# A change to a kernel

A Trainium2 kernel in raw Bass. Each change is traced through the code before it is run; then its result is given, and at the end why.

## The inputs

From the reference program:

~~~python
D_MODEL = 1024
BATCH = 1
SEQ = 128
DEPTH = 1
DEC_BATCH = 1
DEC_SEQ = 512
PAST_LEN = 128
GRID_W = 64
N_HEADS = 4
D_QK = 64
D_V = 128
ATTN_W = N_HEADS * D_V
CONV_W = D_MODEL - ATTN_W
CONV_K = 3
IN_W = 3 * ATTN_W + 3 * CONV_W
N_GROUPS = 4
EXP_PER_GROUP = 4
N_EXPERTS = N_GROUPS * EXP_PER_GROUP
TOP_K = 2
D_EXPERT = 512
ROPE_BASE = 10000.0
Q_BLOCK = 128
EPS = 1e-6
kernel_name = "hymba_diffattn_shortconv_hiermoe_dit_step"
_drawn_inputs = setup_inputs
def setup_inputs(seed: int = 0) -> dict:
    key = jax.random.key(seed)
    ks = jax.random.split(key, 26)
    def nrm(k, shape, s):
        return jax.random.normal(k, shape, jnp.float32) * s
    D = D_MODEL
    return {
        "x_prompt": nrm(ks[0], (BATCH, SEQ, D), 1.0),
        "x_sample": nrm(ks[1], (DEC_BATCH, DEC_SEQ, D), 1.0),
        "cache_k": nrm(ks[2], (DEC_BATCH, DEPTH, N_HEADS, PAST_LEN, 2 * D_QK), 1.0),
        "cache_v": nrm(ks[3], (DEC_BATCH, DEPTH, N_HEADS, PAST_LEN, D_V), 1.0),
        "c": nrm(ks[4], (DEC_BATCH, D), 1.0),
        "c_ctx": nrm(ks[5], (D,), 1.0),
        "w_mod": nrm(ks[6], (DEPTH, D, 6 * D), 0.5 * D ** -0.5),
        "b_mod": nrm(ks[7], (DEPTH, 6 * D), 0.02),
        "g_pre1": 1.0 + nrm(ks[8], (DEPTH, D), 0.02),
        "g_post1": 1.0 + nrm(ks[9], (DEPTH, D), 0.02),
        "g_pre2": 1.0 + nrm(ks[10], (DEPTH, D), 0.02),
        "g_post2": 1.0 + nrm(ks[11], (DEPTH, D), 0.02),
        "w_in": nrm(ks[12], (DEPTH, D, IN_W), D ** -0.5),
        "conv_w": nrm(ks[13], (DEPTH, CONV_K, CONV_W), CONV_K ** -0.5),
        "lambda_q1": nrm(ks[14], (DEPTH, D_QK), 0.1),
        "lambda_k1": nrm(ks[15], (DEPTH, D_QK), 0.1),
        "lambda_q2": nrm(ks[16], (DEPTH, D_QK), 0.1),
        "lambda_k2": nrm(ks[17], (DEPTH, D_QK), 0.1),
        "subln_g": 1.0 + nrm(ks[18], (DEPTH, D_V), 0.02),
        "w_o": nrm(ks[19], (DEPTH, D, D), D ** -0.5),
        "w_router_group": nrm(ks[20], (DEPTH, D, N_GROUPS), D ** -0.5),
        "w_router_expert": nrm(ks[21], (DEPTH, D, N_EXPERTS), D ** -0.5),
        "w_exp_gate": nrm(ks[22], (DEPTH, N_EXPERTS, D, D_EXPERT), D ** -0.5),
        "w_exp_up": nrm(ks[23], (DEPTH, N_EXPERTS, D, D_EXPERT), D ** -0.5),
        "w_exp_down": nrm(ks[24], (DEPTH, N_EXPERTS, D_EXPERT, D), D_EXPERT ** -0.5),
    }
def setup_inputs(seed=0):
    import zlib
    import numpy as np
    out = dict(_drawn_inputs(seed))
    spreads = {}
    factors = {'g_post2': 23.811, 'lambda_q1': 10.934}
    for name, (base, spread) in spreads.items():
        noise = np.random.default_rng([zlib.crc32(name.encode()), seed]).standard_normal(out[name].shape)
        drawn = base * np.exp(spread * noise) if base else spread * noise
        out[name] = __import__('jax').numpy.asarray(drawn.astype(out[name].dtype))
    for name, factor in factors.items():
        out[name] = (out[name] * factor).astype(out[name].dtype)
    return out
~~~

## The kernel

This version passes the check below. Parts that the changes do not touch are left out, as marked.

~~~python
import itertools
import math
from contextlib import ExitStack
import concourse.bass as bass
from concourse import mybir
F32 = mybir.dt.float32
F32R = mybir.dt.float32r
I32 = mybir.dt.int32
U32 = mybir.dt.uint32
ALU = mybir.AluOpType
ACT = mybir.ActivationFunctionType
AX = mybir.AxisListType.X
P = 128
D = 1024
KC = D // P
L_LAT, L_CTX, L_PAST = 512, 128, 128
TB = (L_LAT + L_CTX) // P
CTX = TB - 1
TOK = TB * P
H, DV, DQ = 4, 128, 64
KEYS = L_PAST + L_LAT
N = 512
NEXP, GROUPS, EPG, FE = 16, 4, 4, 512
EPS = 1e-6
SCALE = 1.0 / math.sqrt(DQ)
LAM_INIT = 0.8 - 0.6 * math.exp(-0.3 * 0)
BIG = 1e30
N_MOD, N_IN, N_O = 6 * D // N, 3, 2
MOD_EARLY = 4
RAW, SPLIT = 4, 8
QUARTER = 2 * N
# ... lines 32 to 38 stand in the diff
EDGE = L_LAT + 2
def build(nc, a):
    w_mod = a["w_mod"].rearrange("l (k p) n -> p (l k) n", p=P)
    w_in = a["w_in"].rearrange("l (k p) n -> p (l k) n", p=P)
    w_o = a["w_o"].rearrange("l (k p) n -> p (l k) n", p=P)
    w_eg = a["w_exp_gate"].rearrange("l e (k p) n -> (l e) p k n", p=P)
    w_eu = a["w_exp_up"].rearrange("l e (k p) n -> (l e) p k n", p=P)
    w_ed = a["w_exp_down"].rearrange("l e (k p) n -> (l e) p k n", p=P)
    mod_d = nc.dram_tensor("mod_rows", [2, 6 * D], F32).ap()
    xs_d = nc.dram_tensor("expert_rows", [XS_TILES * P, D], F32).ap()
    os_d = xs_d
    ctx = ExitStack()
    with ctx:
# ... lines 52 to 55 left out
        raw = sb("raw_ring", [P, RAW, QUARTER])
        spl = sb("split_ring", [P, SPLIT, 2, QUARTER], F32R)
        hs = sb("split_rows", [P, 2, KC * TOK], F32R)
        condz = sb("cond_columns", [P, KC, 32])
        sel = sb("row_sums", [P, 2])
        x = sb("x_rows", [P, TB, D])
        catT_mem = sb("catT_mem", [P, KC * TOK])
        qkv = sb("qkv_mem", [P, 8 * D + 512])
        work = sb("work", [P, 2048])
# ... lines 65 to 70 left out
        iota = sb("iota_consts", [P, 64])
        wr = sb("router_weights", [P, KC, GROUPS + NEXP])
        ps = ctx.enter_context(nc.psum_tensor("ps", [P, 8, N], F32))
        psf = ps[:, :, :].rearrange("p b n -> p (b n)")
        xf = x[:, :, :].rearrange("p b d -> p (b d)")
        hS = hs[:, :, :].rearrange("p c (k t) -> p c k t", k=KC)
        cS = hs[:, :, :].rearrange("p c (b k t) -> p c b k t", b=TB, k=KC)
        catT = catT_mem[:, :].rearrange("p (b k t) -> p b k t", b=TB, k=KC)
        h2 = catT_mem[:, :].rearrange("p (b d) -> p b d", b=TB)
        rope = catT_mem[:, 3584:4096].rearrange("p (b c d) -> p b c d", b=4, c=2)
        ck = catT_mem[:, 3072:3584].rearrange("p (h d) -> p h d", h=H)
        qT = qkv[:, 0:H * TOK].rearrange("p (b h t) -> p b h t", b=TB, h=H)
        kT = qkv[:, 2560:2560 + H * 768].rearrange("p (h t) -> p h t", h=H)
        V = qkv[:, 5632:5632 + 6 * N].rearrange("p (b n) -> p b n", b=6)
# ... lines 85 to 109 left out
        rawl = [sem(f"raw_loaded{i}") for i in range(MOE_RAW)]
        early = [sem(f"early_loaded{i}") for i in range(8)]
        x_in = [sem(f"x_in{b}") for b in range(TB)]
        x_again = [sem(f"x_again{b}") for b in range(TB)]
        S = {n: sem(n) for n in (
            "stage_in rope_in ck_in cv_in wr_in "
            "hi lo cond_rows cond_tr cond_cols sel_ready zero_pads bmod_in hf_lat hf_ctx cat_hi cat_lo xT_lo aT_lo consts rms1 xn_ready "
            "lam_prod lam_mm lam_cp lam_exp "
            "mod_q mod_ev mod_sum mod_row col_mm a1_ready modst0 modst1 modout0 modout1 h_tr h_trc hT_lat hT_ctx "
            "z_mm roped v_done qk_tr qkT conv_mm conv_c conv_u conv_y cache_out "
# ... lines 120 to 126 stand in the diff
            return [(kind, c, r) for r in range(lo, hi)]
        def half(h):
            return quarters("mod", MOD_EARLY + h // 2, 2 * (h % 2), 2 * (h % 2) + 2)
        HALVES = {3: (0, 1), 4: (2,), 5: (3, 4), 6: (5,), 7: (6, 7), 8: (8,), 9: (9, 10), 10: (11,),
                  11: (12, 13), 12: (14,), 13: (15,)}
        SUM_AT = {4: 4, 5: 5, 7: 6, 8: 7, 9: 8, 11: 9, 12: 10, 14: 11}
        SPLITS = {2: quarters("in", 1, 0, 1), 3: quarters("in", 1, 1, 3), 4: quarters("in", 1, 3, 4)}
# ... lines 134 to 137 left out
        for u, item, lo, hi in ((0, ("conv", 1), 0, 2), (1, ("conv", 1), 2, 4), (2, ("conv", 2), 0, 2), (3, ("conv", 2), 2, 3),
# ... lines 139 to 141 left out
            STEP_SPLITS[u] = quarters(*item, lo, hi)
# ... lines 143 to 155 left out
        assert PRE_Q == PRE_S + 4 * (N_MOD - MOD_EARLY) and PRE_Q % RAW == 0
        raw_count, raw_value = [0] * RAW, []
        for q in range(PRE_Q):
            raw_count[q % RAW] += 48 if ring[q][0] == "conv" else 16
            raw_value.append(raw_count[q % RAW])
        def weight(n, k, c, lo=0, hi=N):
            o = (k % 2) * N
            return spl[:, (4 * n + k // 2) % SPLIT, c, o + lo:o + hi]
# ... lines 164 to 166 left out
        bias_early = catT_mem[:, 0:MOD_EARLY * N]
        rows_early = [catT_mem[:, 2048:2560], catT_mem[:, 2560:3072]]
        junk = catT_mem[:, 4096:5120]
        rows_late = [xf[:, 0:512], xf[:, 512:1024]]
        norm_of = {4: "g_post1", 5: "g_post1", 8: "g_pre2", 9: "g_pre2", 10: "g_post2", 11: "g_post2"}
        crow = work[0:39, 0:P]
        def early_slot(j):
            return qkv[:, (j % 8) * D:(j % 8 + 1) * D]
# ... lines 175 to 182 left out
        for c in range(MOD_EARLY, N_MOD):
# ... lines 184 to 198 left out
        CONV = [(g, k) for g in range(12) for k in range(KC)]
        WO = [(i, j, k) for i in range(TB) for j in range(N_O) for k in range(0, KC, 2)]
        Cst = work[:, 0:TOK]
        CU = work[:, 656:656 + TOK + 4]
        CUl, CUc = CU[:, 0:EDGE], CU[:, EDGE:TOK + 4]
        taps = work[:, 0:TOK + 2]
        zero_rows = work[:, 1536:2048]
        def two(ap, o, step):
# ... lines 207 to 213 stand in the diff
            return a * c + b if i is None else i * (2 * a) + (a * c + b)
        def pos(tile, j, r):
            return 12 * tile[1] - 4 + 4 * j + r + (4 if tile[0] is None and tile[1] == 0 else 0)
        def moe_split_slot(tile, j, r):
# ... lines 218 to 240 stand in the diff
        rw = {}
        at = [0]
        def rwork(name, n):
            rw[name] = work[:, 1024 + at[0]:1024 + at[0] + n]
            at[0] += n
# ... lines 246 to 252 stand in the diff
                + [qkv[:, 2048:3072]])
        def yg(b, j):
            return ymem[2 * b + j]
        block = ctx.enter_context(nc.Block())
        @block.sync
        def _(sp):
            for b in range(TB):
                src = a["x_sample"][0, b * P:(b + 1) * P, :] if b < CTX else a["x_prompt"][0, :, :]
                sp.dma_start(x[:, b, :], src).then_inc(x_in[b], 16)
            def early_panel(n):
                c = EARLY[n]
                for r in range(4):
                    j = 4 * n + r
                    if j >= 8:
                        sp.wait_ge(S["mod_q"], j - 7)
                    sp.dma_start(early_slot(j).rearrange("p (k n) -> p k n", k=2),
                                 w_mod[:, 2 * r:2 * r + 2, c * N:(c + 1) * N]).then_inc(early[j % 8], 16)
            def quarter_free(q):
                kind, c, r = ring[q]
                if kind == "mod":
                    sp.wait_ge(S["mod_q"], 4 * c + r + 1)
                else:
                    sp.wait_ge(S["lo"], 4 * place[kind, c] + r + 1)
            def ring_in(q):
                kind, c, r = ring[q]
                k = 2 * r
                if q >= RAW:
                    quarter_free(q - RAW)
                if kind == "conv":
                    for part in range(3):
                        o = 3 * N + part * N + c * P
                        sp.dma_start(raw[:, q % RAW, 0:6 * P].rearrange("p (k a n) -> p k a n", k=2, a=3)[:, :, part, :],
                                     w_in[:, k:k + 2, o:o + P]).then_inc(rawl[q % RAW], 16)
                else:
                    src = {"mod": w_mod, "in": w_in, "o": w_o}[kind]
                    sp.dma_start(raw[:, q % RAW, :].rearrange("p (k n) -> p k n", k=2),
                                 src[:, k:k + 2, c * N:(c + 1) * N]).then_inc(rawl[q % RAW], 16)
            early_panel(0)
            early_panel(1)
            for q in range(RAW):
# ... lines 293 to 295 left out
            for q in range(RAW, PRE_Q):
                ring_in(q)
            def x_back(b):
                src = a["x_sample"][0, b * P:(b + 1) * P, :] if b < CTX else a["x_prompt"][0, :, :]
                sp.dma_start(x[:, b, :], src).then_inc(x_again[b], 16)
            def row_in(out, v, c, done):
                sp.dma_start(out[:, c, :], mod_d[c:c + 1, v * D:(v + 1) * D].broadcast_to([P, D])).then_inc(done, 16)
            sp.wait_ge(S["modout0"], 16 * (N_MOD - MOD_EARLY) // 2)
            sp.wait_ge(S["modout1"], 16 * (N_MOD - MOD_EARLY) // 2)
            x_back(3)
            x_back(CTX)
            sp.wait_ge(S["conv_y"], 8)
            sp.wait_ge(S["zeroed"], 32 * XS_TILES)
            for c in range(2):
                row_in(gate1, 2, c, S["gate1_in"])
            sp.wait_ge(S["lo"], PRE_S)
            for c in range(2):
                row_in(scale2, 4, c, S["scale2_in"])
            for c in range(2):
                row_in(shift2, 3, c, S["shift2_in"])
            sp.wait_ge(S["pv_mm"], LAST + 1)
            sp.wait_ge(S["o_tr"], TB)
            for b in range(3):
                x_back(b)
            def expert_quarters(tile, j, src, e):
                for r in range(4):
                    out = moe_raw(tile, j, r)
                    n = pos(tile, j, r)
# ... lines 324 to 329 stand in the diff
                    rows = slice(2 * r, 2 * r + 2)
                    if src is w_ed:
                        rows = slice(r, r + 1)
                    else:
                        out = out.rearrange("p (k n) -> p k n", k=2)
                    sp.dma_start(out, src[e, :, rows, :].rearrange("a p k n -> p (a k) n")
                                 ).then_inc(moe_sem(tile, j, r), 16)
            def rows_in(tile):
                p = tile[1] % 2
                sp.wait_ge(S["xs_tr"], lin(tile, 1, -1))
                at = lin(tile, P, 0)
                src = xs_d[at:at + P, :] if tile[0] is None else xs_d[bass.ds(at, P), :]
                sp.dma_start(xtile[p], src).then_inc(S[f"xs_in{p}"], 16)
            def expert_of(tile):
                if tile[0] is None:
                    return slice(tile[1], tile[1] + 1)
                e = sp.value_load(steer[0:1, bass.ds(lin(tile, 1, 0), 1)], min_val=0, max_val=NEXP - 1)
                return bass.ds(e, 1)
            def tile_in(tile):
                rows_in((tile[0], tile[1] + 1))
                e = expert_of(tile)
                expert_quarters(tile, 0, w_eg, e)
# ... lines 352 to 370 stand in the diff
            pool.memset(tri[:, :], 1.0).then_inc(S["pool_chain"], 1)
            pool.memset(bias_early, 0.0).then_inc(S["zero_pads"], 1)
            pool.memset(condz[:, :, :], 0.0).then_inc(S["zero_pads"], 1)
            pool.memset(ones[:, :], 1.0).then_inc(S["consts"], 1)
            pool.memset(epsc, EPS).then_inc(S["consts"], 1)
            pool.memset(col(181), 0.0).then_inc(S["os_out0"], 16)
            pool.memset(col(182), 0.0).then_inc(S["os_out1"], 16)
            pool.wait_ge(S["pool_chain"], 2)
            pool.affine_select(out=ident[:, :], in_=ident[:, :], compare_op=ALU.not_equal, fill=1.0, base=0,
                               pattern=[[-1, P]], channel_multiplier=1).then_inc(S["consts"], 1)
            pool.affine_select(out=tri[:, :], in_=tri[:, :], compare_op=ALU.is_gt, fill=0.0, base=0,
                               pattern=[[1, P]], channel_multiplier=-1).then_inc(S["consts"], 1)
            pool.iota(iota[:, 0:16], pattern=[[1, 16]], base=0, channel_multiplier=0,
                      allow_small_or_imprecise_dtypes=True).then_inc(S["consts"], 1)
# ... lines 385 to 394 left out
                    pool.dma_start(grow, a[norm_of[c]][:, (c % 2) * N:(c % 2 + 1) * N].broadcast_to([2, N])).then_inc(S[f"modst{c % 2}"], 16)
            pool.wait_ge(S["h_tr"], KC)
            stage_mod(MOD_EARLY)
            stage_mod(MOD_EARLY + 1)
            for c in range(MOD_EARLY, N_MOD):
                pool.wait_ge(S["mod_row"], c - MOD_EARLY + 1)
# ... lines 401 to 406 stand in the diff
            pool.wait_ge(S["roped"], 2 * TB)
            pool.wait_ge(S["qk_tr"], 2 * TB)
            pool.wait_ge(S["cache_out"], 32)
            pool.memset(zero_rows, 0.0).then_inc(S["zero_src"], 1)
            pool.wait_ge(S["zero_src"], 1)
            for t in range(XS_TILES):
                for j in range(2):
                    pool.dma_start(xs_d[t * P:(t + 1) * P, j * 512:(j + 1) * 512], zero_rows).then_inc(S["zeroed"], 16)
            pool.wait_ge(S["zeroed"], 32 * XS_TILES)
            pool.wait_ge(S["slots"], 1)
            for b in range(TB):
                for j in range(2):
                    pool.indirect_dma_start(out=xs_d[:, :], out_offset=bass.IndirectOffsetOnAxis(ap=idx[:, j, b:b + 1], axis=0),
                                            in_=h2[:, b, :], in_offset=None).then_inc(S["scattered"], 16)
            pool.wait_ge(S["steer_ready"], 1)
# ... lines 422 to 424 left out
            pool.tensor_tensor(col(180), epsc, epsc, ALU.add).then_inc(S["pool_chain"], 1)
# ... lines 426 to 432 left out
        def _(act):
            n_chain = [0]
            def link(ins):
                n_chain[0] += 1
                ins.then_inc(S["act_chain"], 1)
                act.wait_ge(S["act_chain"], n_chain[0])
            act.dma_start(work[0:8, 0:P], a["c"].rearrange("b (k p) -> (b k) p", p=P)).then_inc(S["stage_in"], 16)
            act.dma_start(work[8:16, 0:P], a["c_ctx"].rearrange("(k p) -> k p", p=P)).then_inc(S["stage_in"], 16)
            act.dma_start(work[16:24, 0:P], a["g_pre1"].rearrange("l (k p) -> (l k) p", p=P)).then_inc(S["stage_in"], 16)
            act.dma_start(work[24:36, 0:P], a["conv_w"].rearrange("l t (c p) -> (l t c) p", p=P)).then_inc(S["stage_in"], 16)
            act.dma_start(work[36:37, 0:P], a["subln_g"]).then_inc(S["stage_in"], 16)
            for r, pair in enumerate((("lambda_q1", "lambda_q2"), ("lambda_k1", "lambda_k2"))):
                for s, name in enumerate(pair):
                    act.dma_start(work[37 + r:38 + r, s * DQ:(s + 1) * DQ], a[name]).then_inc(S["stage_in"], 16)
# ... lines 447 to 449 left out
            nc.scalar.activation(work[0:16, 0:P], work[0:16, 0:P], ACT.Silu).then_inc(S["cond_rows"], 1)
            def split_hi(item):
# ... lines 452 to 455 left out
                act.wait_ge(rawl[q % RAW], raw_value[q])
# ... lines 457 to 462 left out
                nc.scalar.copy(spl[:, (4 * n + r) % SPLIT, 0, 0:m], raw[:, q % RAW, 0:m]).then_inc(S["hi"], 1)
# ... lines 464 to 468 left out
            def hf_rows(k):
                return work[:, TOK * (k % 2):TOK * (k % 2 + 1)]
# ... lines 471 to 488 left out
            for k in range(4, KC):
                h_chunk(k)
            def mod_rows_out(c):
                act.wait_ge(S["mod_q"], 4 * (c + 1))
# ... lines 493 to 507 left out
            for g in range(3, 3 * TB):
# ... lines 509 to 515 left out
                elif g == 5:
                    q_out(2)
                    q_out(3)
                elif g == 6:
                    q_out(4)
                elif 7 <= g <= 12:
# ... lines 522 to 559 left out
            def heads_out(i):
                act.wait_ge(S["o_tr"], i + 1)
                b = BLOCKS[i]
                nc.scalar.activation(h2[:, b, 0:N], pt_ps[:, 0:N], ACT.Identity, scale=subg).then_inc(S["o_cat"], 1)
# ... lines 564 to 572 left out
            def cat_hi(i):
# ... lines 574 to 576 left out
                nc.scalar.copy(hs[:, 0, b * D:(b + 1) * D], h2[:, b, :]).then_inc(S["cat_hi"], 1)
            def mixer_square(i):
# ... lines 579 to 582 left out
                if i < 2:
                    nc.scalar.copy(h2[:, b, :], psf[:, banks:banks + D]).then_inc(S["wo_ev"], 1)
# ... lines 585 to 592 left out
            def h2T_out(i):
                act.wait_ge(S["h2_tr"], i + 1)
                if i >= 1:
                    act.wait_ge(S["lg_mm"], i)
# ... lines 597 to 652 left out
                        act.wait_ge(S[("u_mm", "dn_mm", "g_mm")[j]], lin(tile, 4, (-3, -7, 1)[j] + r))
# ... lines 654 to 656 left out
            act.wait_ge(S["oh_ready"], 1)
# ... lines 658 to 660 left out
            def xT_hi(tile):
                act.wait_ge(S["xs_tr"], lin(tile, 1, 1))
# ... lines 663 to 667 left out
            def out_rows(tile):
# ... lines 669 to 671 left out
                act.wait_ge(S[f"os_out{p}"], 16 * (c // 2) + 16 if i is None else 16 * i + (16 * (c // 2) + 16))
# ... lines 673 to 680 left out
                    act.wait_ge(S["act_a"], lin(tile, 1, 0))
# ... lines 682 to 691 left out
            act.wait_ge(S["steer_ready"], 1)
# ... lines 693 to 696 left out
            later = act.value_load(steer[0:1, 30:31], min_val=NEXP // 2 - 1, max_val=MAX_PAIRS - 1)
# ... lines 698 to 715 left out
        def _(dve):
            n_chain = [0]
            def link(ins):
                n_chain[0] += 1
                ins.then_inc(S["dve_chain"], 1)
                dve.wait_ge(S["dve_chain"], n_chain[0])
            tt, ts, stt = nc.vector.tensor_tensor, nc.vector.tensor_scalar, nc.vector.scalar_tensor_tensor
# ... lines 723 to 726 left out
            nc.vector.tensor_copy(condz[:, :, 0:2].rearrange("p k c -> p c k"),
                                  ps[:, 7, 0:2 * KC].rearrange("p (c k) -> p c k", c=2)).then_inc(S["cond_cols"], 1)
# ... lines 729 to 733 left out
            for b in range(TB):
                ts(x[:, b, :], x[:, b, :], rstd[:, b:b + 1], None, ALU.mult).then_inc(S["xn_ready"], 1)
# ... lines 736 to 738 left out
            def split_lo(item):
# ... lines 740 to 744 left out
                tt(spl[:, slot, 1, 0:m], raw[:, rslot, 0:m], spl[:, slot, 0, 0:m].bitcast(F32), ALU.subtract).then_inc(S["lo"], 1)
            def mod_rows_out(n):
                c = EARLY[n]
                dve.wait_ge(S["mod_q"], 4 * (n + 1))
                if n >= 2:
                    dve.wait_ge(S["col_mm"], n - 1)
                tt(rows_early[n % 2], ps[:, 4 + n % 2, :], bias_early[:, c * N:(c + 1) * N], ALU.add).then_inc(S["mod_ev"], 1)
            def mod_columns(f):
# ... lines 753 to 759 left out
                ts(col(183), epsc, 1.0, None, ALU.mult).then_inc(S["a1_ready"], 1)
            def hf_rows(k):
                return work[:, TOK * (k % 2):TOK * (k % 2 + 1)]
            def h_ctx(k):
# ... lines 764 to 767 left out
                ts(hf_rows(k)[:, L_LAT:TOK], ps[:, 2, o:o + P], A1[:, 1, k:k + 1], B1[:, 1, k:k + 1],
                   ALU.mult, ALU.add).then_inc(S["hf_ctx"], 1)
# ... lines 770 to 800 left out
            def rope_rows(g):
# ... lines 802 to 826 left out
                tt(qr(g), t1, t2, ALU.add).then_inc(S["roped"], 1)
            def mod_row(c):
# ... lines 829 to 834 left out
                if c in norm_of:
                    link(tt(row, src, brow, ALU.add))
                    one = 1.0 if c in (8, 9) else 0.0
                    stt(row, row, one, grow, ALU.add, ALU.mult).then_inc(S["mod_row"], 1)
                else:
                    tt(row, src, brow, ALU.add).then_inc(S["mod_row"], 1)
# ... lines 841 to 866 left out
            def combine(u):
# ... lines 868 to 873 left out
                stt(p, e2_mem[:, 0:nk], t, p, ALU.mult, ALU.add).then_inc(S["p_ready"], 1)
# ... lines 875 to 880 left out
            def conv_taps(cb):
                dve.wait_ge(S["conv_u"], 2 * cb + 2)
                n = TOK + 2
                link(ts(taps, CU[:, 0:n], convw[:, 0, cb:cb + 1], None, ALU.mult))
                link(stt(taps, CU[:, 1:n + 1], convw[:, 1, cb:cb + 1], taps, ALU.mult, ALU.add))
                link(stt(taps, CU[:, 2:n + 2], convw[:, 2, cb:cb + 1], taps, ALU.mult, ALU.add))
            def conv_out(cb):
# ... lines 888 to 890 left out
                tt(catT[:, 3:5, H + cb, :], ps[:, CONV_BANK + 1, 0:HIGH].rearrange("p (b t) -> p b t", b=2),
                   two(work, LOW, P + 2), ALU.mult).then_inc(S["conv_y"], 1)
            def block_var(i):
                dve.wait_ge(S["o_evac"], H * (i + 1))
                s1 = sm[:, H * i:H * (i + 1), 0]
                link(stt(em, s1, EPS, s1, ALU.mult, ALU.mult))
                stt(vv, oss[:, H * i:H * (i + 1)], 1.0 / DV, em, ALU.mult, ALU.add).then_inc(S["o_var"], 1)
# ... lines 898 to 901 left out
            def cat_lo(i):
                b = BLOCKS[i]
                dve.wait_ge(S["cat_hi"], i + 1)
                tt(hs[:, 1, b * D:(b + 1) * D], h2[:, b, :], hs[:, 0, b * D:(b + 1) * D].bitcast(F32), ALU.subtract).then_inc(S["cat_lo"], 1)
            def mixer_add(i):
# ... lines 907 to 909 left out
                rows = h2[:, b, :] if i < 2 else psf[:, banks:banks + D]
# ... lines 911 to 914 left out
                link(stt(h2[:, b, :], rows, rs2[:, b:b + 1], gate1[:, c, :], ALU.mult, ALU.mult))
                tt(x[:, b, :], x[:, b, :], h2[:, b, :], ALU.add).then_inc(S["x2s"], 1)
            def second_norm(i):
# ... lines 918 to 923 left out
                link(stt(h2[:, b, :], x[:, b, :], rs3[:, b:b + 1], scale2[:, c, :], ALU.mult, ALU.mult))
                tt(h2[:, b, :], h2[:, b, :], shift2[:, c, :], ALU.add).then_inc(S["h2s"], 1)
            maxes(0)
            combine(0)
            for u in range(LAST + 1):
# ... lines 929 to 931 left out
                elif u < 12 and u % 3 == 2:
# ... lines 933 to 947 left out
                elif u == 15:
                    second_norm(0)
                elif u == 16:
                    cat_lo(3)
                elif u == 17:
                    mixer_add(1)
                elif u == 18:
# ... lines 955 to 962 left out
            def split_lo_moe(tile, j):
                for r in range(4):
                    dve.wait_ge(S["hi"], moe_lo(tile, j, r))
                    slot = moe_split_slot(tile, j, r)
                    tt(spl[:, slot, 1, :], moe_raw(tile, j, r), spl[:, slot, 0, :].bitcast(F32), ALU.subtract).then_inc(S["lo"], 1)
            split_lo_moe((None, 0), 0)
            dve.wait_ge(S["lg_mm"], TB)
            dve.wait_ge(S["consts"], 5)
            link(nc.vector.tensor_copy(logit[:, :, :], ps[:, 5, 0:TB * 20].rearrange("p (b n) -> p b n", b=TB)))
            v3 = lambda name, b=TB: rw[name].rearrange("p (b n) -> p b n", b=b)
            bcast = lambda ap, n: ap.rearrange("p (b o) -> p b o", o=1).broadcast_to([P, TB, n])
            G, E16 = logit[:, :, 0:GROUPS], logit[:, :, GROUPS:]
            link(ts(rw["io8"], iota[:, 0:16], -1.0, 16.0, ALU.mult, ALU.add))
            link(ts(rw["e128"], iota[:, 0:16], float(P), None, ALU.mult))
            def first_max(out, vals, m, n):
                io = rw["io8"][:, 0:n].rearrange("p (o n) -> p o n", o=1).broadcast_to([P, TB, n])
                link(nc.vector.reduce_max(m, vals, axis=AX))
                link(tt(out, vals, bcast(m, n), ALU.is_equal))
                link(tt(out, out, io, ALU.mult))
                link(nc.vector.reduce_max(rw["f"], out, axis=AX))
                link(tt(out, out, bcast(rw["f"], n), ALU.is_equal))
            first_max(v3("oh"), G, rw["gm"], GROUPS)
            link(tt(v3("dg"), G, bcast(rw["gm"], GROUPS), ALU.subtract))
            oh4 = rw["oh"].rearrange("p (b g o) -> p b g o", b=TB, o=1).broadcast_to([P, TB, GROUPS, EPG])
            v4 = lambda ap: ap.rearrange("p b (g e) -> p b g e", g=GROUPS)
            link(tt(v4(v3("E")), v4(E16), oh4, ALU.mult))
            link(ts(v4(v3("t80")), oh4, -1.0, BIG, ALU.add, ALU.mult))
            link(tt(v3("E"), v3("E"), v3("t80"), ALU.add))
            first_max(v3("o1"), v3("E"), rw["m1"], NEXP)
            link(stt(v3("E"), v3("o1"), -4 * BIG, v3("E"), ALU.mult, ALU.add))
            first_max(v3("o2"), v3("E"), rw["m2"], NEXP)
            link(tt(v3("A"), v3("o1"), v3("o2"), ALU.add))
            tt(rw["d2"], rw["m2"], rw["m1"], ALU.subtract).then_inc(S["oh_ready"], 1)
            dve.wait_ge(S["exp0"], len(UNITS) + 2)
            link(nc.vector.reduce_sum(rw["sg"], v3("eg"), axis=AX))
            link(nc.vector.reciprocal(rw["ps"], rw["sg"]))
            link(ts(rw["m1"], rw["e2"], 1.0, None, ALU.add))
            link(nc.vector.reciprocal(rw["m2"], rw["m1"]))
            link(tt(gate[:, 0, :], rw["m2"], rw["ps"], ALU.mult))
# ... lines 1002 to 1007 stand in the diff
                link(stt(rw["nt"], cntp, float(P * j), rw["nt"], ALU.is_gt, ALU.add))
            link(nc.vector.tensor_tensor_scan(rw["st"], ones[:, 0:16], rw["nt"], 0.0, ALU.mult, ALU.add))
            link(tt(rw["b2"], rw["st"], rw["nt"], ALU.subtract))
            link(ts(rw["b2"], rw["b2"], float(NEXP - 1), float(P), ALU.add, ALU.mult))
            for j, o in enumerate(("o1", "o2")):
                for out, w in (("r", v3("R")), ("bA", rw["e128"].rearrange("p (o n) -> p o n", o=1).broadcast_to([P, TB, 16])),
                               ("bB", rw["b2"].rearrange("p (o n) -> p o n", o=1).broadcast_to([P, TB, 16]))):
                    link(tt(v3("t80"), v3(o), w, ALU.mult))
                    link(nc.vector.reduce_sum(rw[out], v3("t80"), axis=AX))
                link(tt(rw["bB"], rw["bB"], rw["bA"], ALU.subtract))
                link(stt(rw["bB"], rw["r"], float(P), rw["bB"], ALU.is_ge, ALU.mult))
                link(tt(rw["bA"], rw["bA"], rw["bB"], ALU.add))
                link(tt(rw["r"], rw["r"], rw["bA"], ALU.add))
                link(nc.vector.tensor_copy(idx[:, j, :], rw["r"]))
            dve.wait_ge(S["h2s"], TB)
            nc.vector.tensor_copy(rw["np"], rw["gm"][:, 0:1]).then_inc(S["slots"], 1)
            cmp = rw["cmp"][0:1, :].rearrange("p (t e) -> p t e", t=10)
            link(tt(cmp, rw["st"][0:1, :].rearrange("p (o e) -> p o e", o=1).broadcast_to([1, 10, 16]),
                    iota[0:1, 0:10].rearrange("p (t o) -> p t o", o=1).broadcast_to([1, 10, 16]), ALU.is_le))
            link(nc.vector.reduce_sum(rw["tt"][0:1, 0:10], cmp, axis=AX))
            link(ts(rw["tt"][0:1, 0:10], rw["tt"][0:1, 0:10], float(NEXP - 1), None, ALU.min))
            link(nc.vector.memset(steer[:, :], 0))
            link(nc.vector.tensor_copy(steer[0:1, 16:26], rw["tt"][0:1, 0:10]))
            link(nc.vector.tensor_copy(steer[0:1, 0:16], iota[0:1, 0:16]))
            link(ts(rw["tile"][0:1, 0:5], iota[0:1, 0:5], 2.0, None, ALU.mult))
            link(tt(rw["tile"][0:1, 8:13], rw["st"][0:1, 15:16].broadcast_to([1, 5]), rw["tile"][0:1, 0:5], ALU.is_gt))
            link(nc.vector.reduce_sum(rw["np"][0:1, :], rw["tile"][0:1, 8:13], axis=AX))
            link(ts(rw["np"][0:1, :], rw["np"][0:1, :], float(NEXP // 2), None, ALU.add))
            link(nc.vector.tensor_copy(steer[0:1, 31:32], rw["np"][0:1, :]))
            link(ts(steer[0:1, 30:31], rw["np"][0:1, :], -1.0, None, ALU.add))
            nc.vector.tensor_copy(rw["np"], rw["gm"][:, 0:1]).then_inc(S["steer_ready"], 1)
# ... lines 1039 to 1046 left out
            def gated(tile):
                dve.wait_ge(S["sil"], lin(tile, 1, 1))
                dve.wait_ge(S["u_mm"], lin(tile, 4, 4))
                if tile[0] is not None or tile[1] > 0:
                    dve.wait_ge(S["a_tr"], lin(tile, 1, 0))
                tt(act_rows, ps[:, 1, :], sil, ALU.mult).then_inc(S["act_a"], 1)
            def expert_tile(tile):
                split_lo_moe(tile, 0)
                aT_lo((tile[0], tile[1] - 1))
                split_lo_moe(tile, 1)
# ... lines 1057 to 1065 stand in the diff
            later = dve.value_load(steer[0:1, 30:31], min_val=NEXP // 2 - 1, max_val=MAX_PAIRS - 1)
            with dve.Fori(0, later) as i:
                expert_tile((i, 2))
                expert_tile((i, 3))
            split_lo_moe((later, 2), 0)
            aT_lo((later, 1))
            dve.wait_ge(S["gate2_in"], 32)
            for b in range(TB):
                dve.wait_ge(gathered[b], 32)
                link(ts(yg(b, 1), yg(b, 1), gate[:, 1, b:b + 1], None, ALU.mult))
                stt(yg(b, 0), yg(b, 0), gate[:, 0, b:b + 1], yg(b, 1), ALU.mult, ALU.add).then_inc(S["ysq"], 1)
            for b in range(TB):
# ... lines 1078 to 1080 left out
                link(stt(yg(b, 0), yg(b, 0), rs4[:, b:b + 1], gate2[:, c, :], ALU.mult, ALU.mult))
                tt(yg(b, 1), yg(b, 0), x[:, b, :], ALU.add).then_inc(S["yout"], 1)
        @block.tensor
        def _(pe):
            mm = nc.tensor.matmul
            def part_ready(n, k):
                if k % 2 == 0:
                    pe.wait_ge(S["lo"], 4 * n + k // 2 + 1)
            PASSES = ((0, 0), (0, 1), (1, 0))
            def mod_early(n):
                if n >= 2:
                    pe.wait_ge(S["a1_ready"], 1)
                for k in range(KC):
# ... lines 1094 to 1097 left out
                    ins = mm(ps[g:g + 32, 4 + n % 2, :], condz[:, k, :], early_slot(j)[:, (k % 2) * N:(k % 2 + 1) * N],
                             start=(k < 4), stop=(k >= 4))
                    if k % 2:
                        ins.then_inc(S["mod_q"], 1)
            def mod_cols(n):
                pe.wait_ge(S["mod_ev"], n + 1)
                for j in range(4):
                    ins = mm(ps[:, 4 + n % 2, 2 * j:2 * j + 2], rows_early[n % 2][:, j * P:(j + 1) * P], sel[:, :], start=True, stop=True)
                ins.then_inc(S["col_mm"], 1)
            def mod_half(h):
                c, s = MOD_EARLY + h // 2, h % 2
                if s == 0:
                    if c == MOD_EARLY:
                        pe.wait_ge(S["hf_ctx"], KC)
                    elif c == MOD_EARLY + 1:
                        pe.wait_ge(S["roped"], 1)
                    elif c >= MOD_EARLY + 2:
                        pe.wait_ge(S["mod_row"], c - MOD_EARLY - 1)
                for j in range(4):
                    k = 4 * s + j
                    q = at_ring["mod", c, k // 2]
                    if k % 2 == 0:
                        pe.wait_ge(rawl[q % RAW], raw_value[q])
                    ins = mm(ps[32 * j:32 * j + 32, mod_bank(c), :], condz[:, k, :], raw[:, q % RAW, (k % 2) * N:(k % 2 + 1) * N],
                             start=(s == 0), stop=(s == 1))
                    if k % 2:
                        ins.then_inc(S["mod_q"], 1)
            def mod_sums(c):
                pe.wait_ge(S["mod_ev"], c + 1)
                mm(ps[0:2, mod_bank(c), :], sel[:, :], rows_late[c % 2], start=True, stop=True).then_inc(S["mod_sum"], 1)
# ... lines 1128 to 1142 left out
            def z_first(k):
# ... lines 1144 to 1146 left out
                for g, bank in enumerate((3, 6, 7)):
                    for s, m in PASSES:
                        ins = mm(ps[:, bank, :], hS[:, s, k, g * P:(g + 1) * P], weight(n, k, m),
                                 start=(k == 0 and s + m == 0), stop=(k == KC - 1 and s == 1))
                    if k == KC - 1:
# ... lines 1152 to 1156 left out
            mm(ps[:, 6, 0:1], ones[0:DQ, :], lamp[0:DQ, :], start=True, stop=True)
            mm(ps[:, 3, 0:1], ones[DQ:P, :], lamp[DQ:P, :], start=True, stop=True).then_inc(S["lam_mm"], 1)
# ... lines 1159 to 1235 left out
            def conv_chunk(g, k):
# ... lines 1237 to 1243 left out
                for s, m in PASSES:
                    w = conv_weight(n, k, s, part)
                    ends = dict(start=(k == 0 and s + m == 0), stop=(k == KC - 1 and s == 1))
                    mm(ps[:, CONV_BANK, 0:LOW], w, hS[:, m, k, 0:LOW], **ends)
                    ins = mm(ps[:, CONV_BANK + 1, 0:HIGH], w, hS[:, m, k, LOW:TOK], **ends)
                if k == KC - 1:
                    ins.then_inc(S["conv_mm"], 1)
            def wo_chunk(i, j, k):
# ... lines 1252 to 1256 left out
                pe.wait_ge(S["lo"], 4 * place["o", j] + k // 2 + 1)
                for kk in (k, k + 1):
                    for s, m in PASSES:
                        ins = mm(ps[:, banks + j, :], cS[:, s, b, kk, :], weight(place["o", j], kk, m),
                                 start=(kk == 0 and s + m == 0), stop=(kk == KC - 1 and s == 1))
                if j == 1 and k == KC - 2:
                    ins.then_inc(S["wo_mm"], 1)
            def scores(u):
# ... lines 1265 to 1269 left out
                else:
                    pe.wait_ge(S["mod_row"], N_MOD - MOD_EARLY)
                qa, qb = qT[0:DQ, b, h, :], qT[DQ:P, b, h, :]
                ka, kb = kT[0:DQ, h, :], kT[DQ:P, h, :]
                if b < CTX:
                    mm(psf[:, 0:512], qa, ka[:, 0:512], start=True, stop=True)
                    mm(psf[:, 1024:1536], qb, kb[:, 0:512], start=True, stop=True)
                    mm(psf[:, 512:640], qa, ka[:, 512:640], start=True, stop=True).then_inc(S["s_mm"], 1)
                    mm(psf[:, 1536:1664], qb, kb[:, 512:640], start=True, stop=True).then_inc(S["s_mm"], 1)
                else:
                    mm(psf[:, 0:P], qa, ka[:, KEYS:KEYS + P], start=True, stop=True).then_inc(S["s_mm"], 1)
                    mm(psf[:, 1024:1024 + P], qb, kb[:, KEYS:KEYS + P], start=True, stop=True).then_inc(S["s_mm"], 1)
# ... lines 1282 to 1291 left out
            def pv(u):
# ... lines 1293 to 1295 left out
                for j in range(nb):
                    kb = j if BLOCKS[i] < CTX else 5
                    ins = mm(o_ps, pt_mem[:, j * P:(j + 1) * P], V[:, kb, h * P:(h + 1) * P], start=(j == 0), stop=(j == nb - 1))
# ... lines 1299 to 1315 left out
            for u in range(LAST + 1):
# ... lines 1317 to 1321 left out
                elif u >= 12:
# ... lines 1323 to 1328 left out
                elif u == 11:
# ... lines 1330 to 1332 left out
            def router(i):
                b = BLOCKS[i]
                pe.wait_ge(S["h2s"], i + 1)
                if i >= 1:
                    pe.wait_ge(S["h2T_ev"], i)
                for k in range(KC):
                    ins = nc.tensor.transpose(psf[:, 3072 + k * P:3072 + (k + 1) * P], h2[:, b, k * P:(k + 1) * P], ident[:, :])
                ins.then_inc(S["h2_tr"], 1)
                pe.wait_ge(S["h2T_ev"], i + 1)
                for k in range(KC):
                    ins = mm(ps[:, 5, b * 20:(b + 1) * 20], h2T[:, k * P:(k + 1) * P], wr[:, k, :], start=(k == 0), stop=(k == KC - 1))
                ins.then_inc(S["lg_mm"], 1)
# ... lines 1345 to 1356 left out
            pe.wait_ge(S["oh_ready"], 1)
            A = rw["A"].rearrange("p (b n) -> p b n", b=TB)
            for b in range(TB):
                for j in range(b):
                    mm(ps[:, 4, b * 16:(b + 1) * 16], ones[:, :], A[:, j, :], start=(j == 0), stop=False)
                mm(ps[:, 4, b * 16:(b + 1) * 16], tri[:, :], A[:, b, :], start=(b == 0), stop=True)
            for j in range(TB):
                ins = mm(ps[:, 4, 80:96], ones[:, :], A[:, j, :], start=(j == 0), stop=(j == TB - 1))
            ins.then_inc(S["cum_mm"], 1)
# ... lines 1366 to 1372 stand in the diff
            def gate_up(tile):
                pe.wait_ge(S["xT_lo"], lin(tile, 2, 2))
                for j in range(2):
                    for k in range(KC):
                        if k % 2 == 0:
                            pe.wait_ge(S["lo"], moe_lo(tile, j, k // 2))
                        slot = moe_split_slot(tile, j, k // 2)
                        for s, m in PASSES:
                            ins = mm(ps[:, j, :], xS[:, s, k, :], spl[:, slot, m, (k % 2) * N:(k % 2 + 1) * N],
                                     start=(k == 0 and s + m == 0), stop=(k == KC - 1 and s == 1))
                        if k % 2:
                            ins.then_inc(S[("g_mm", "u_mm")[j]], 1)
            def a_transposes(tile):
                pe.wait_ge(S["act_a"], lin(tile, 1, 1))
                for k in range(4):
                    ins = nc.tensor.transpose(ps[:, 4, k * P:(k + 1) * P], act_rows[:, k * P:(k + 1) * P], ident[:, :])
                ins.then_inc(S["a_tr"], 1)
            def down(tile, turn, j):
                pe.wait_ge(S["aT_lo"], lin(tile, 1, 1))
                if tile[0] is not None or tile[1] > 0:
                    pe.wait_ge(S["o_act"], lin(tile, 1, 0))
                for k in range(4):
                    pe.wait_ge(S["lo"], moe_lo(turn, j, k))
                    for half in range(2):
                        for s, m in PASSES:
                            ins = mm(ps[:, 5 + half, :], aS[:, s, k, :], spl[:, moe_split_slot(turn, j, k), m, half * N:(half + 1) * N],
                                     start=(k == 0 and s + m == 0), stop=(k == 3 and s == 1))
                    ins.then_inc(S["dn_mm"], 1)
            def expert_tile(tile):
                gate_up(tile)
# ... lines 1403 to 1410 stand in the diff
            expert_tile((None, 1))
            later = pe.value_load(steer[0:1, 30:31], min_val=NEXP // 2 - 1, max_val=MAX_PAIRS - 1)
            with pe.Fori(0, later) as i:
                expert_tile((i, 2))
                expert_tile((i, 3))
            down((later, 1), (later, 2), 0)
_INS = ["x_prompt", "x_sample", "cache_k", "cache_v", "c", "c_ctx", "w_mod", "b_mod", "g_pre1", "g_post1", "g_pre2",
# ... lines 1418 to 1421 left out
def rope_tables():
    import numpy as np
    t = np.arange(L_LAT)
    inv = (np.float32(10000.0) ** (-np.arange(16, dtype=np.float32) / np.float32(16))).astype(np.float32)
    ar = (t // 64).astype(np.float32)[:, None] * inv
    ac = (t % 64).astype(np.float32)[:, None] * inv
    ang = np.concatenate([ar, ar, ac, ac], -1)
    sign = np.concatenate([-np.ones(16), np.ones(16)] * 2).astype(np.float32)
    return np.stack([np.cos(ang), np.sin(ang) * sign]).astype(np.float32)
def kernel(**inputs):
    import numpy as np
# ... lines 1433 to 1436 left out
    for name in _INS:
        v = np.ascontiguousarray(inputs[name])
# ... lines 1439 to 1447 left out
~~~

## The check

Each version is built for the chip and then run in the instruction-level simulator with its race detector on. The run must end, and the outputs must be finite and agree with the reference within bounds. A version can fail by a data race, a semaphore race, a deadlock, NaN or inf, wrong values, a read of memory that it has not written, or a refusal by the build. The simulator fills memory that was never written with NaN and refuses most reads of bytes that still belong to an earlier tile.

## Change 1, to the kernel above

~~~diff
--- before.py
+++ after.py
@@ -32,7 +32,7 @@
 MAX_TILES = NEXP + (2 * TOK - 1) // P
 MAX_PAIRS = (MAX_TILES + 1) // 2
 XS_TILES = 2 * MAX_PAIRS + 1
-MOE_RAW = 8
+MOE_RAW = 12
 EARLY = (0, 2, 1, 3)
 BLOCKS = (3, CTX, 0, 1, 2)
 LOW, HIGH = 3 * P, 2 * P
@@ -120,7 +120,7 @@
             "s_mm neg_max exp0 exp1 p_ready p_tr pt_act pv_mm o_evac o_var o_root o_norm o_tr o_cat "
             "gate1_in scale2_in shift2_in gate2_in "
             "wo_mm wo_ev x2s rt2s rt3s h2s h2_tr h2T_ev lg_mm "
-            "oh_ready cum_mm slots steer_ready zero_src zeroed scattered "
+            "count_in first_oh oh_ready cum_mm slots steer_ready zero_src zeroed scattered "
             "xs_in0 xs_in1 xs_tr xT_act g_mm u_mm sil act_a a_tr aT_ev dn_mm o_act os_out0 os_out1 "
             "ysq yrt yout y_dma dve_chain act_chain pool_chain").split()}
         def quarters(kind, c, lo=0, hi=4):
@@ -207,7 +207,7 @@
             return ap[:, o:o + 2 * step].rearrange("p (b t) -> p b t", b=2)[:, :, 0:P]
         gate1 = work[:, 0:2048].rearrange("p (c d) -> p c d", c=2)
         scale2, shift2 = raw[:, 0:2, :], raw[:, 2:4, :]
-        gate2 = qkv[:, 0:2048].rearrange("p (c d) -> p c d", c=2)
+        gate2 = qkv[:, 4096:6144].rearrange("p (c d) -> p c d", c=2)
         h2T = qkv[:, 6144:7168]
         def lin(tile, a, b):
             i, c = tile
@@ -218,23 +218,30 @@
             return (PRE_S + pos(tile, j, r)) % SPLIT
         def moe_raw(tile, j, r):
             n = pos(tile, j, r) % MOE_RAW
-            return qkv[:, 2048 + 1024 * n:3072 + 1024 * n] if n < 4 else raw[:, n - 4, :]
+            if n < 4:
+                return qkv[:, 2048 + 1024 * n:3072 + 1024 * n]
+            if n < 8:
+                return raw[:, n - 4, :]
+            o = (0, 1024, 6144, 7168)[n - 8]
+            return qkv[:, o:o + 1024]
         def moe_sem(tile, j, r):
             n = pos(tile, j, r) % MOE_RAW
-            return rawl[RAW + n] if n < 4 else rawl[n - 4]
+            return rawl[n - 4] if 4 <= n < 8 else rawl[RAW + (n if n < 4 else n - 4)]
         def moe_lo(tile, j, r):
             n = PRE_S + pos(tile, j, r) + 1
             return n if tile[0] is None else tile[0] * 24 + n
         def moe_loaded(tile, j, r):
             n = pos(tile, j, r)
-            v = (raw_count[n % MOE_RAW - 4] if n % MOE_RAW >= 4 else 0) + 16 * (n // MOE_RAW + 1)
-            return v if tile[0] is None else tile[0] * 48 + v
+            v = (raw_count[n % MOE_RAW - 4] if 4 <= n % MOE_RAW < 8 else 0) + 16 * (n // MOE_RAW + 1)
+            return v if tile[0] is None else tile[0] * 32 + v
         xtile = [catT_mem[:, 0:1024], catT_mem[:, 1024:2048]]
         ostage = [catT_mem[:, 2048:3072], catT_mem[:, 3072:4096]]
-        act_rows = catT_mem[:, 4608:5120]
+        act_rows = qkv[:, 8192:8704]
         xS = hs[:, :, 0:1024].rearrange("p c (k t) -> p c k t", k=KC)
         aS = hs[:, :, 1024:1536].rearrange("p c (k t) -> p c k t", k=4)
         sil = work[:, 1024:1536]
+        oneh = work[:, 0:640].rearrange("p (b s) -> p b s", b=TB)
+        count = condz[:, :, :].rearrange("p k c -> p (k c)")[:, 0:P]
         gathered = [sem(f"gathered{b}") for b in range(TB)]
         def qr(g):
             return work[:, 1024 + 512 * (g % 2):1536 + 512 * (g % 2)]
@@ -246,7 +253,7 @@
         for name, n in (("gm", 5), ("eq", 20), ("oh", 20), ("dg", 20), ("eg", 20), ("sg", 5), ("ps", 5), ("E", 80),
                         ("o1", 80), ("o2", 80), ("m1", 5), ("m2", 5), ("d2", 5), ("e2", 5), ("t80", 80), ("f", 5),
                         ("A", 80), ("R", 80), ("nt", 16), ("st", 16), ("b2", 16), ("r", 5), ("bA", 5), ("bB", 5),
-                        ("tt", 16), ("cmp", 160), ("tile", 16), ("np", 1), ("io8", 16), ("e128", 16)):
+                        ("tt", 16), ("cmp", 160), ("tile", 16), ("v", 5), ("np", 1), ("io8", 16), ("e128", 16)):
             rwork(name, n)
         assert at[0] <= 1024
         ymem = ([raw[:, n, :] for n in range(RAW)] + [catT_mem[:, n * D:(n + 1) * D] for n in range(TB)]
@@ -324,6 +331,8 @@
                     if tile[0] is None and n < MOE_RAW:
                         if n == 4:
                             sp.wait_ge(S["h2s"], TB)
+                        elif n == 10:
+                            sp.wait_ge(S["lg_mm"], TB)
                     else:
                         v = PRE_S + n - MOE_RAW + 1
                         sp.wait_ge(S["lo"], v if tile[0] is None else tile[0] * 24 + v)
@@ -352,19 +361,23 @@
                 expert_quarters(tile, 1, w_eu, e)
                 expert_quarters(tile, 2, w_ed, expert_of((tile[0], tile[1] - 1)))
             expert_quarters((None, 0), 0, w_eg, slice(0, 1))
-            for c in range(2):
-                row_in(gate2, 5, c, S["gate2_in"])
             expert_quarters((None, 0), 1, w_eu, slice(0, 1))
+            expert_quarters((None, 1), 0, w_eg, slice(1, 2))
+            expert_quarters((None, 1), 1, w_eu, slice(1, 2))
             sp.wait_ge(S["scattered"], 16 * 2 * TB)
-            sp.dma_start(xtile[0], xs_d[0:P, :]).then_inc(S["xs_in0"], 16)
+            sp.wait_ge(S["xs_tr"], 1)
             sp.dma_start(xtile[1], xs_d[P:2 * P, :]).then_inc(S["xs_in1"], 16)
-            tile_in((None, 1))
+            sp.dma_start(xtile[0], xs_d[2 * P:3 * P, :]).then_inc(S["xs_in0"], 16)
+            expert_quarters((None, 1), 2, w_ed, slice(0, 1))
             sp.wait_ge(S["steer_ready"], 1)
             later = sp.value_load(steer[0:1, 30:31], min_val=NEXP // 2 - 1, max_val=MAX_PAIRS - 1)
             with sp.Fori(0, later) as i:
                 tile_in((i, 2))
                 tile_in((i, 3))
             expert_quarters((later, 2), 0, w_ed, expert_of((later, 1)))
+            sp.wait_ge(S["lo"], moe_lo((later, 1), 1, 3))
+            for c in range(2):
+                row_in(gate2, 5, c, S["gate2_in"])
         @block.gpsimd
         def _(pool):
             pool.memset(ident[:, :], 0.0).then_inc(S["pool_chain"], 1)
@@ -401,6 +414,9 @@
                 pool.dma_start(mod_d[:, c * N:(c + 1) * N], mod_mem(c)[2]).then_inc(S[f"modout{c % 2}"], 16)
                 if c + 2 < N_MOD:
                     stage_mod(c + 2)
+            pool.wait_ge(S["mod_q"], 4 * N_MOD)
+            pool.iota(count, pattern=[[1, P]], base=1, channel_multiplier=0,
+                      allow_small_or_imprecise_dtypes=True).then_inc(S["count_in"], 1)
             with nc.allow_non_contiguous_dma(reason="router columns"):
                 pool.dma_start(wr[:, :, 0:GROUPS], a["w_router_group"].rearrange("l (k p) n -> p (l k) n", p=P)).then_inc(S["wr_in"], 16)
                 pool.dma_start(wr[:, :, GROUPS:], a["w_router_expert"].rearrange("l (k p) n -> p (l k) n", p=P)).then_inc(S["wr_in"], 16)
@@ -1002,6 +1018,11 @@
             link(tt(gate[:, 1, :], gate[:, 0, :], rw["e2"], ALU.mult))
             dve.wait_ge(S["cum_mm"], 1)
             link(nc.vector.tensor_copy(v3("R"), ps[:, 4, 0:TB * 16].rearrange("p (b n) -> p b n", b=TB)))
+            dve.wait_ge(S["count_in"], 1)
+            link(stt(rw["v"], v3("R")[:, :, 0], 1.0, v3("A")[:, :, 0], ALU.add, ALU.mult))
+            for b in range(TB):
+                ins = ts(oneh[:, b, :], count, rw["v"][:, b:b + 1], None, ALU.is_equal)
+            ins.then_inc(S["first_oh"], 1)
             cntp = ps[:, 4, 80:96]
             link(ts(rw["nt"], cntp, float(P), None, ALU.is_gt))
             for j in range(2, 5):
@@ -1057,9 +1078,9 @@
                 split_lo_moe(tile, 2)
                 gated(tile)
                 xT_lo((tile[0], tile[1] + 1))
-            split_lo_moe((None, 0), 1)
             dve.wait_ge(S["steer_ready"], 1)
             xT_lo((None, 0))
+            split_lo_moe((None, 0), 1)
             gated((None, 0))
             xT_lo((None, 1))
             expert_tile((None, 1))
@@ -1366,7 +1387,8 @@
             def x_transposes(tile):
                 p = tile[1] % 2
                 i, c = tile
-                pe.wait_ge(S[f"xs_in{p}"], 16 * (c // 2) + 16 if i is None else 16 * i + (16 * (c // 2) + 16))
+                n = 16 * ((c + 1) // 2)
+                pe.wait_ge(S[f"xs_in{p}"], n if i is None else 16 * i + n)
                 for k in range(KC):
                     ins = nc.tensor.transpose(ps[:, 2 + k // 4, (k % 4) * P:(k % 4 + 1) * P], xtile[p][:, k * P:(k + 1) * P], ident[:, :])
                 ins.then_inc(S["xs_tr"], 1)
@@ -1403,8 +1425,14 @@
                 x_transposes((tile[0], tile[1] + 1))
                 down((tile[0], tile[1] - 1), tile, 2)
                 a_transposes(tile)
+            pe.wait_ge(S["h2s"], TB)
+            pe.wait_ge(S["first_oh"], 1)
+            for k in range(KC):
+                for b in range(TB):
+                    ins = mm(ps[:, 2 + k // 4, (k % 4) * P:(k % 4 + 1) * P], h2[:, b, k * P:(k + 1) * P], oneh[:, b, :],
+                             start=(b == 0), stop=(b == TB - 1))
+            ins.then_inc(S["xs_tr"], 1)
             pe.wait_ge(S["steer_ready"], 1)
-            x_transposes((None, 0))
             gate_up((None, 0))
             x_transposes((None, 1))
             a_transposes((None, 0))
~~~

### Trace

1. Hunks in order.
 - `MOE_RAW = 12`: ring depth, and the length of `rawl`.
 - `count_in`, `first_oh` are new semaphores.
 - `gate2` moves to `qkv[:, 4096:6144]`.
 - `moe_raw`/`moe_sem`/`moe_loaded` get a third slot class, in `qkv` at 0, 1024, 6144, 7168. `act_rows` moves to `qkv[:, 8192:8704]`. `oneh` is `work[:, 0:640]`; `count` lies in `condz`.
 - A 5-wide `v` joins the router scratch.
 - SP: a `lg_mm` wait at n == 10; tile 1's gate and up panels are loaded early; the tile 0 row load is gone; tile 2 rows load directly; `gate2` loads at the end.
 - Pool: `iota` into `count`.
 - DVE: `v`, `oneh`, `first_oh`; `split_lo_moe((None, 0), 1)` is moved.
 - PE: a new `xs_in` formula; 40 matmuls into banks 2 and 3 replace tile 0's transposes.

2. Ring positions. `pos` gives tile (None,0): j=0 → 0..3, j=1 → 4..7. Tile (None,1): 8..11, 12..15, 16..19. Tile (i,2): 20..31, (i,3): 32..43. One loop trip advances 24 = 2·12, so a slot is static and is filled twice a trip, 32 increments. `tile[0] * 32 + v` fits.

3. Semaphores per slot. Slots 4..7 use `rawl[0..3]`, slots 0..3 use `rawl[4..7]`, slots 8..11 use `RAW + n - 4` = `rawl[8..11]`; twelve exist and none is shared. Slot 8: n=8 waits 16; n=20 waits 16·(20//12+1)=32; n=32 waits 48; trip i=1, n=20 waits 64. Slot 4: n=4 waits raw_count+16, n=16 raw_count+32. The counts follow the loads.

4. Slot reuse. For n ≥ 12 the producer waits `PRE_S + n - MOE_RAW + 1`: n=12 waits for lo of quarter 0, n=20 for quarter 8, n=43 for quarter 31. `split_lo_moe` waits `hi` before lo, so both readers are finished. No overwrite of live raw data.

5. First fill of the new slots. Could n=8,9 (`qkv` 0:2048) hit live qT? SP has already passed `pv_mm >= LAST + 1`, after which scores are finished; the old `gate2` was written there from the same point on. n=10 at 6144:7168 is exactly `h2T`; its last reader is the router matmul, and `sp.wait_ge(S["lg_mm"], TB)` stands before it. n=11 at 7168:8192 holds V, whose readers are covered by `pv_mm`. The cache output DMA might read qT, kT or V: Pool waits `cache_out` 32 before zeroing, and SP waits `zeroed`, so that is ordered also. Aliases in lines 85 to 109 are not printed.

6. Does the `lg_mm` wait deadlock? The router needs h2s, h2T and wr, none issued by SP after this point; the x reloads and gate rows come earlier. DVE does quarters 0..3 before its own `lg_mm` wait, and those were loaded first. It closes.

7. `act_rows` at 8192:8704: the row ends at 8·1024+512 = 8704, in bounds. V block 5 was there. The write in `gated` waits `u_mm`, hence lo, hence SP loads made after `pv_mm` and `zeroed`. The move matters, because the old place was h2 block 4, which the scatter may still be reading when tile 0 now runs.

8. Other h2 storage in danger while the scatter runs: `xtile` (blocks 0, 1) and `ostage` (blocks 2, 3). SP waits `scattered` 160 and `xs_tr` 1 before either `xtile` load, so both the scatter and the PE gather have finished reading. `ostage` gets tile 0's output only after `down`, which PE runs behind `gate_up((None, 1))`, which needs `xT_lo` 4, `xs_tr` 2 and `xs_in1` 16; that last is issued after `scattered`. The same chain orders the output DMA into `os_d = xs_d` rows 0..127 behind the scatter's writes.

9. `xs_in` arithmetic. n = 16·((c+1)//2). Tile 1: xs_in1 ≥ 16, first load. Tile (0,2): xs_in0 ≥ 16, the direct load of rows 256..383. Tile (0,3): xs_in1 ≥ 32, from `rows_in` behind xs_tr ≥ 2. Tile (0,4): xs_in0 ≥ 32, loaded behind xs_tr ≥ 3. Trip i=1, tile (1,2): 16+16 = 32, the same load; (1,4): 48. All exact. Total `xs_tr` still counts one per tile, since the gather increments it once.

10. The gather's values. `tri[p,t]` is 1 for t > p, so R is an exclusive rank. v = (R+1)·A is rank+1 for expert 0's tokens and 0 otherwise; `count` runs 1..128, so column r is one for rank r. Rank ≥ 128 matches nothing; in the index arithmetic such rows get the bB offset. Expert 0 with r < 128 has destination r, so columns equal tile 0's rows. The product `h2.T @ oneh` is [features, slots], the layout of the transposes; empty slots become zero, as zeroed rows gave. Every element of `oneh` is written.

11. PSUM. In bank 2, groups k=0..3 run one after another, each finished at b=4 before the next `start`. The Trainium skill's page on PSUM says `first_mm` clears bits and not data across the bank, so finished columns stay. Banks 2 and 3 may still be read by mixers, but PE waits `h2s` TB, which comes after every mixer read. Meanwhile DVE reads `cntp` in bank 4: a different bank. `xT_lo` 2 and then `gate_up` precede the next write of banks 2 and 3.

12. `count` in `condz`: mod_early adds 4·4 = 16, sixteen halves add 2 each = 32, total 48 = `4 * N_MOD`. Pool waits for all readers before `iota`; DVE waits `count_in` 1. 128 of 256 columns are used. fp32 iota is already used by this kernel.

13. DVE neighbours. R is linked, v is linked before use as a pointer scalar, both start at partition 0. The five `oneh` writes are independent; the increment is on the last. Is that enough for the first four? The PSUM page states VectorE's queue is strict FIFO, and the VectorE page describes the next op starting once the pipe drains, so the last completes last. `work[0:640]` held `gate1`, last read by DVE's mixer adds before h2s. Scratch total is 893 ≤ 1024, above column 1024, so no overlap with `oneh`.

14. `sil` overlaps router scratch at `work` 1024:1536. PE's `steer_ready` wait still stands before `gate_up((None, 0))`, so `sil` cannot be written early.

15. Moved split. DVE now does xT_lo(0) before lo of quarters 4..7. ACT's xT_hi needs `xs_tr` 1, which PE gives after `first_oh`, without lo of 4..7. SP's n=16..19 wait for those lo, and tile 0's up product waits for them; no cycle. ACT's exact order (lines 693 to 696) is not printed, but its hi work does not need those lo values.

16. `gate2` at the end: slots 2 and 3 are last used at pos 14 and 15 of the last tile, which as (later,1), j=1, r=3 is exactly the lo waited for. The final 20..23 go to slots 8..11, away from it. `ymem` ends at `qkv` 3072, also apart. DVE waits `gate2_in` 32.

17. Weighing. No fault was found. The riskiest access is early tile 0 work beside the running scatter over h2; `sp.wait_ge(S["scattered"], 16 * 2 * TB)` with `xs_tr` 1, and the moved `act_rows`, close it. The remaining risk is an unprinted alias of `qkv` or `work`. The version is expected to pass.

Verdict before the run: it passes the check (chance of passing: 85 in 100).

### Result

The version passed the check. It also gave the right result on a Trainium2 chip.

## Why change 1 passed

A near version failed with a data race:

~~~text
RaceCondition: Single-core race (core 0)
WRITE(catT_mem) without proper synchronization with prior op READ(catT_mem) that updates scattered to 160, but this WRITE only waited on scattered >= 0. The prior op is SDMA packets on SWDGE queue 0 (qPoolDynamic) engines 0,1,2,3,4,5,6,7,8,9,10,11,12,13,14,15 (#91 on engine 0).
Prior Instruction I-750 :  PL DMACopy out=[dt.float32@expert_rows_set:[[1024, 3456], [1, 1024]]] in=[dt.float32@catT_mem_set+4096:[[5120, 128], [1, 1024]], dt.uint32@slot_index_set+9:[[10, 128], [1, 1]], R[Pool_last_index_748]] queue=qPoolDynamic mode=Copy oob_is_err=True cce_op=AluOpType.bypass single_packet=False ant_dge_precooked=False  update:S[scattered]+=16
[cut]
~~~

From that version to this one:

~~~diff
--- before.py
+++ after.py
@@ -208,5 +208,5 @@
         gate1 = work[:, 0:2048].rearrange("p (c d) -> p c d", c=2)
         scale2, shift2 = raw[:, 0:2, :], raw[:, 2:4, :]
-        gate2 = qkv[:, 0:2048].rearrange("p (c d) -> p c d", c=2)
+        gate2 = qkv[:, 4096:6144].rearrange("p (c d) -> p c d", c=2)
         h2T = qkv[:, 6144:7168]
         def lin(tile, a, b):
@@ -237,5 +237,5 @@
         xtile = [catT_mem[:, 0:1024], catT_mem[:, 1024:2048]]
         ostage = [catT_mem[:, 2048:3072], catT_mem[:, 3072:4096]]
-        act_rows = catT_mem[:, 4608:5120]
+        act_rows = qkv[:, 8192:8704]
         xS = hs[:, :, 0:1024].rearrange("p c (k t) -> p c k t", k=KC)
         aS = hs[:, :, 1024:1536].rearrange("p c (k t) -> p c k t", k=4)
@@ -376,5 +376,5 @@
                 tile_in((i, 3))
             expert_quarters((later, 2), 0, w_ed, expert_of((later, 1)))
-            sp.wait_ge(S["lo"], moe_lo((later, 1), 0, 3))
+            sp.wait_ge(S["lo"], moe_lo((later, 1), 1, 3))
             for c in range(2):
                 row_in(gate2, 5, c, S["gate2_in"])
~~~

The easiest place to break is tile 0's first compute write into the memory that holds `h2`. In the kernel before the change, `act_rows` also lay at `catT_mem[:, 4608:5120]`. It was safe there because tile 0 began with `x_transposes((None, 0))`, which waits for `xs_in0`, and SP issued that load after `sp.wait_ge(S["scattered"], 16 * 2 * TB)`.

Now tile 0 comes from `h2` and `oneh` by matmul, so `gated((None, 0))` has no chain to `scattered`. The Pool scatters may still be reading `h2`.

The near version kept the old place. Its message names a read of `catT_mem_set+4096`, 1024 wide, with `slot_index_set+9`: block 4, j=1, the last scatter, columns 4096 to 5119. Old `act_rows` lies inside that range. The message cuts off the writer, so `gated((None, 0))` is likely, not named; it "only waited on scattered >= 0".

The line that keeps it right is `act_rows = qkv[:, 8192:8704]`, which held V block 5, whose readers SP waits out with `pv_mm` and `zeroed` before loading tile 0's weights. Two other reuses of the memory of `h2`, `xtile` and `ostage`, stay behind `scattered`.

The deciding rule, from the message: a write over bytes an earlier DMA reads must be ordered behind that DMA, here by a wait on that DMA's semaphore. The Trainium skill's DMA page likewise names the completion semaphore as the author's ordering.

The trace in hindsight. The forecast was right. Step 7 decided it: it named old `act_rows` as `h2` block 4, still read by the scatter, and step 8 closed `xtile` and `ostage` behind `scattered` 160.

Step 13 is false in "the next op starting once the pipe drains": the Trainium skill's VectorE page adds that a next op that is not held starts earlier, and the second to fifth `oneh` writes keep the same start quadrants. Its FIFO ground and conclusion stand.

Step 15's claim about ACT's hi work rests on left-out lines; the printed ACT wait on `u_mm` shows it can depend on matmuls fed by lo values. Step 5 leaves unprinted aliases open. The pass settles both for the simulator, and the chip run gave the right result.

To carry over. When a tile's input is taken straight from on-chip rows instead of a load that waited for a DMA, list every later write into those rows' memory and check that each still waits for the DMAs reading it.
